# A change to a kernel

A Trainium2 kernel in Tile. Each change is traced through the code before it is run; then its result is given, and at the end why.

## The inputs

From the reference program:

~~~python
D_MODEL = 1024
BATCH = 1
SEQ = 2048
DEPTH = 1
DEC_BATCH = 8
DEC_SEQ = 4
PAST_LEN = 16384
PAGE_SIZE = 128
D_ATT = D_MODEL // 2
N_HEADS_ATT = 8
HEAD_DIM_ATT = D_ATT // N_HEADS_ATT
D_MLSTM = D_MODEL - D_ATT
N_HEADS_MLSTM = 4
HEAD_DIM_MLSTM = D_MLSTM // N_HEADS_MLSTM
D_MIX = D_ATT + D_MLSTM
ROT_DIM = HEAD_DIM_ATT // 4
ROPE_THETA = 500000.0
DILATED_PATTERNS = ((128, 1), (512, 4), (2048, 16))
MAX_WINDOW = 2048
ATT_BLOCK = 128
CONV_WIDTH = 4
MLSTM_CHUNK = 128
EPS = 1e-6
NEG_INF = -1e30
SPLIT_SIZES = (D_ATT, D_ATT, D_ATT, D_ATT,
               D_MLSTM, D_MLSTM, D_MLSTM, D_MLSTM, D_MLSTM, N_HEADS_MLSTM, N_HEADS_MLSTM)
N_IN = sum(SPLIT_SIZES)
kernel_name = 'hymba_dilated_attn_mlstm_decode_step'
_drawn_inputs = setup_inputs
def setup_inputs(seed: int = 0) -> dict:
    key = jax.random.key(seed)
    ks = jax.random.split(key, 20)
    win_buf = min(MAX_WINDOW, PAST_LEN)
    nrm = lambda k, shp: jax.random.normal(k, shp, dtype=jnp.float32)
    return {
        'x_prompt': nrm(ks[0], (BATCH, SEQ, D_MODEL)),
        'x_sample': nrm(ks[1], (DEC_BATCH, DEC_SEQ, D_MODEL)),
        'cache_win_k': nrm(ks[2], (DEPTH, DEC_BATCH, win_buf, N_HEADS_ATT, HEAD_DIM_ATT)),
        'cache_win_v': nrm(ks[3], (DEPTH, DEC_BATCH, win_buf, N_HEADS_ATT, HEAD_DIM_ATT)),
        'state_conv': nrm(ks[4], (DEPTH, DEC_BATCH, CONV_WIDTH - 1, 2 * D_MLSTM)),
        'state_C': 0.1 * nrm(ks[5], (DEPTH, DEC_BATCH, N_HEADS_MLSTM, HEAD_DIM_MLSTM, HEAD_DIM_MLSTM)),
        'state_n': 0.1 * nrm(ks[6], (DEPTH, DEC_BATCH, N_HEADS_MLSTM, HEAD_DIM_MLSTM)),
        'state_m': 0.5 * nrm(ks[7], (DEPTH, DEC_BATCH, N_HEADS_MLSTM)),
        'norm_g': 1.0 + 0.02 * nrm(ks[8], (DEPTH, D_MODEL)),
        'w_in': nrm(ks[9], (DEPTH, D_MODEL, N_IN)) * D_MODEL ** -0.5,
        'conv_w': nrm(ks[10], (DEPTH, CONV_WIDTH, 2 * D_MLSTM)) * CONV_WIDTH ** -0.5,
        'conv_b': 0.02 * nrm(ks[11], (DEPTH, 2 * D_MLSTM)),
        'b_i': 0.1 * nrm(ks[12], (DEPTH, N_HEADS_MLSTM)),
        'b_f': jnp.linspace(3.0, 6.0, N_HEADS_MLSTM, dtype=jnp.float32)[None] + 0.1 * nrm(ks[13], (DEPTH, N_HEADS_MLSTM)),
        'mlstm_norm_g': 1.0 + 0.02 * nrm(ks[14], (DEPTH, D_MLSTM)),
        'w_out': nrm(ks[15], (DEPTH, D_MIX, D_MODEL)) * D_MIX ** -0.5,
        'final_norm_g': 1.0 + 0.02 * nrm(ks[16], (D_MODEL,)),
    }
def setup_inputs(seed=0):
    import zlib
    import numpy as np
    out = dict(_drawn_inputs(seed))
    spreads = {}
    factors = {}
    for name, (base, spread) in spreads.items():
        noise = np.random.default_rng([zlib.crc32(name.encode()), seed]).standard_normal(out[name].shape)
        drawn = base * np.exp(spread * noise) if base else spread * noise
        out[name] = __import__('jax').numpy.asarray(drawn.astype(out[name].dtype))
    for name, factor in factors.items():
        out[name] = (out[name] * factor).astype(out[name].dtype)
    return out
~~~

## The kernel

This version passes the check below. Parts that the changes do not touch are left out, as marked.

~~~python
import math
from contextlib import ExitStack, contextmanager
import numpy as np
import concourse.bass as bass
import concourse.bass_isa as bass_isa
import concourse.tile as tile
from concourse import mybir
F32 = mybir.dt.float32
I32 = mybir.dt.int32
F16 = mybir.dt.float16
BF16 = mybir.dt.bfloat16
AF = mybir.ActivationFunctionType
ALU = mybir.AluOpType
AX = mybir.AxisListType
PSUM = bass.MemoryType.PSUM
DRAM = bass.MemoryType.DRAM
P = 128
S = 2048
NT = S // P
D = 1024
KT = D // P
HA = 8
DA = 64
HB = 4
NB = 8
NTOK = 4
NS = NB * NTOK
WB = 2048
EPS = 1e-6
BIG = 3.0e38
XSC = 1024.0
USC = 2.0 ** -19
PSC = 2.0 ** 14
KLN = -0.5 * math.log(128.0)
ROW = 66
# ... lines 36 to 42 stand in the diff
@contextmanager
# ... lines 44 to 53 stand in the diff
            if e in last:
                G.tc.add_manual_dep(i, last[e].name, dep, reason="in_order")
            last[e] = i
def weight_loads(G, pool, src, n, tags=("wf", "wf")):
    half = KT // 2
    wf = []
    for j, tag in enumerate(tags):
        w = pool.tile([P, half, n], F32, tag=tag, name="wf", bufs=2 if tag == "wf" else 1)
        G.nc.sync.dma_start(out=w, in_=src[:, j * half:(j + 1) * half, :])
        wf.append(w)
    return wf
def absmax(G, mx, wf, j):
    G.nc.vector.tensor_reduce(mx[:, j:j + 1], wf[j // 2][:, j % 2 * 2:j % 2 * 2 + 2], AX.XY, ALU.max, apply_absolute_value=True)
def weight_scale(G, mx, inv, g, rowscale=1.0 / XSC):
# ... lines 68 to 72 left out
    if g is not None:
# ... lines 74 to 77 left out
    if g is not None:
        nc.vector.tensor_scalar(sc, g, sc[:, 0:1], None, ALU.mult)
    nc.vector.tensor_scalar(inv, ar, rowscale, None, ALU.mult)
    return lambda kt: sc[:, 0:1] if g is None else sc[:, kt:kt + 1]
# ... lines 82 to 88 left out
def weights(G, pool, inv, wf, n, g=None, rowscale=1.0 / XSC, sb=None, dst=None, use=None, shared=0):
# ... lines 90 to 92 left out
    for j in range(4):
        absmax(G, mx, wf, j)
    scale = weight_scale(G, mx, inv, g, rowscale)
    for j in range(2):
        ks = slice(j * half, (j + 1) * half)
        if sb is None:
            t = pool.tile([P, 2, half, n], F16, tag="wst", name="wst")
# ... lines 100 to 120 left out
def norm_columns(G, pool, pp, xf, x16, n, tag="", other=None, eng=None, chain=None):
# ... lines 122 to 129 left out
    ps = pp.tile([P, 512], F32, tag="misc", name="ps_ss")
# ... lines 131 to 164 left out
def sample_sum(G, pool, out, ps, sc, n, tag="dhalf"):
# ... lines 166 to 177 left out
class SampleAttention:
    def __init__(self, G, I, O, pool, pp):
        self.G, self.I, self.O, self.pool, self.pp = G, I, O, pool, pp
# ... lines 181 to 196 left out
        G, nc, pool = self.G, self.G.nc, self.pool
        ps = self.pp.tile([P, 512], F32, tag="proj", name="ps_dp", bufs=4)
# ... lines 199 to 214 left out
        G, nc = self.G, self.G.nc
        ps = self.pp.tile([P, 512], F32, tag="proj", name="ps_dm", bufs=4)[:2 * NS]
# ... lines 217 to 227 left out
    def new_rows(self):
        G, nc, O = self.G, self.G.nc, self.O
# ... lines 230 to 234 left out
        mask = self.c32[:, 0:4].unsqueeze(2).broadcast_to([NS, NTOK, HA])
# ... lines 236 to 240 left out
        G, nc = self.G, self.G.nc
# ... lines 242 to 259 left out
        G, nc = self.G, self.G.nc
# ... lines 261 to 273 left out
        G, nc, pool = self.G, self.G.nc, self.pool
# ... lines 275 to 329 left out
        G, nc = self.G, self.G.nc
# ... lines 331 to 346 left out
def phase_a(G, I, O):
# ... lines 348 to 350 left out
    with ExitStack() as st:
        wa = st.enter_context(tc.tile_pool(name="wa", reuse_waits="tile", bufs=1))
        pool = st.enter_context(tc.tile_pool(name="a", reuse_waits="tile", bufs=1))
        pp = st.enter_context(tc.tile_pool(name="ap", reuse_waits="tile", bufs=2, space=PSUM))
# ... lines 355 to 358 left out
        G.rope_p = wa.tile([P, NT, 32], F32, tag="rope_p", name="rope_p")
        G.gates = wa.tile([P, 8, NT], F32, tag="gates", name="gates")
        G.xd = wa.tile([P, KT, 2, NS], F16, tag="xd", name="xd")
# ... lines 362 to 374 left out
        def unit(i, j):
            x16 = x16s[i // 2]
            tok = slice((i % 2) * P, (i % 2 + 1) * P)
            rows = slice(i * P, (i + 1) * P)
            ps = pp.tile([P, 512], F32, tag="proj", name="ps_proj", bufs=4)
# ... lines 380 to 399 left out
            nc.sync.dma_start(out=scr.rearrange("r t e -> t r e")[rows], in_=t16.rearrange("p (r h) e -> p r (h e)", r=4))
            if j:
                o = pool.tile([P, 512], F32, tag="kvout", name="kvout")
                nc.gpsimd.tensor_scalar(o, u, G.isc[:, j:j + 1], 0.0, ALU.mult, ALU.add)
                nc.sync.dma_start(out=O["p_win_k" if j == 1 else "p_win_v"][rows, :], in_=o)
        def gate_unit(i):
            tok = slice((i % 2) * P, (i % 2 + 1) * P)
            pg = pp.tile([P, 512], F32, tag="misc", name="ps_g")
            token_matmuls(nc, pg[:, :8], x16s[i // 2], tok, ghi, glo, slice(0, 8))
            nc.vector.tensor_scalar(G.gates[:, :, i], pg[:, :8], ginv, None, ALU.mult)
        def w_load(j):
            c0 = j * 512 if j < 4 else 4096
            return weight_loads(G, pool, wv[:, :, c0:c0 + 512], 512, ("d_qb", "wst") if j % 2 else ("wf", "wf"))
        def prepare(j, wf):
            weights(G, pool, G.wainv[:, j:j + 1], wf, 512, G.gcol, sb=wp[j], shared=SHARED)
            scales(j)
        def start(xf0, xf1, w0, w1):
            xf, x16, sq, oth, ps, bc = [xf0, xf1], [], [], [], [], []
            for g in range(2):
                x16.append(pool.tile([P, 2, KT, 256], F16, tag="x16", name="x16", bufs=2))
                sq.append(pool.tile([P, 4, 256], F32, tag="sq", name="sq") if g == 0 else pool.tile([P, KT, 256], F32, tag="d_kv", name="sq1", bufs=2)[:, 0:4])
                oth.append(x16[g][:, 1].rearrange("p k t -> p (k t)").bitcast(F32).rearrange("p (k t) -> p k t", k=4))
                ps.append(pp.tile([P, 512], F32, tag="misc", name="ps_ss"))
            def adds(g, eng):
                s = sq[g]
                eng.tensor_tensor(s, s, oth[g], ALU.add)
                eng.tensor_tensor(s[:, 0:2], s[:, 0:2], s[:, 2:4], ALU.add)
                eng.tensor_tensor(s[:, 0], s[:, 0], s[:, 1], ALU.add)
            def root(g):
                for j in range(2):
                    nc.tensor.matmul(ps[g][:, j:j + 1], lhsT=sq[g][:, 0, j * P:(j + 1) * P], rhs=G.ones[:, 0:1], start=True, stop=True)
                y = rsqrt(nc, G.small, ps[g][:, :2], 1.0 / (D * XSC * XSC), 2, P, tag="n", eps=EPS / (XSC * XSC), eng=nc.gpsimd)
# ... lines 432 to 442 left out
            nc.scalar.activation(sq[0], xf0[:, 0:4], AF.Square)
            nc.vector.tensor_tensor(oth[0], xf0[:, 4:8], xf0[:, 4:8], ALU.mult)
            adds(0, nc.vector)
            absmax(G, mx[0], w0, 0)
            root(0)
            for j in range(1, 4):
                absmax(G, mx[0], w0, j)
# ... lines 450 to 462 stand in the diff
                    nc.scalar.activation(hi0[:, kt + 1], wk(kt + 1), AF.Copy, scale=scale(kt + 1))
                if kt % 2 == 0 and c < 3:
                    scaled(0, cut(c + 1))
                low_part(G, lo0[:, kt], wk(kt), scale(kt), hi0[:, kt], kt in ONPOOL)
                if kt % 2 == 0:
                    rest(0, cut(c))
            for j in range(WM):
# ... lines 470 to 475 left out
            for j in range(WM, 4):
# ... lines 477 to 493 left out
        nc.vector.tensor_reduce(gm, G.gcol, AX.X, ALU.max, apply_absolute_value=True)
        nc.gpsimd.partition_all_reduce(G.gmax, gm, P, bass_isa.ReduceOp.max)
        w0 = w_load(0)
        xf1, w1 = x_load(1, "d_kv"), w_load(1)
        constants_in(G, I)
# ... lines 499 to 511 stand in the diff
                nc.sync.dma_start(out=xs, in_=I["xsT"].rearrange("(kt p) t -> p kt t", p=P))
                norm_columns(G, pool, pp, xs, G.xd.rearrange("p k a t -> p a k t"), NS, tag="s")
            for i in range(4):
                unit(i, j)
# ... lines 516 to 519 left out
        SA = SampleAttention(G, I, O, pool, pp)
        for j in range(5):
            SA.project(j, hi[j], lo[j])
        pg = pp.tile([P, 512], F32, tag="misc", name="ps_gs")
        sample_matmuls(nc, pg[:2 * NS, :8], G.xd, ghi, glo, slice(0, 8))
# ... lines 525 to 528 left out
        for i in range(4, NT):
            if i % 2 == 0 and i // 2 + 1 < 8:
                xprep(i // 2 + 1)
            for j in range(5 if i < NT - LATE else 3):
                unit(i, j)
            gate_unit(i)
            if i <= 9:
                j = i - 4
                if j < 4:
                    wf = weight_loads(G, pool, wv[:, :, 2048 + j * 512:2560 + j * 512], 512)
                    weights(G, pool, G.cinv[:, j:j + 1], wf, 512, G.gcol, dst=G.w_scr[j], use=SA.mlstm_part(j))
                else:
                    wf = weight_loads(G, pool, wo[:, :, (j - 4) * 512:(j - 3) * 512], 512)
                    weights(G, pool, G.cinv[:, j:j + 1], wf, 512, None, rowscale=1.0, dst=G.w_scr[j])
# ... lines 543 to 546 left out
            elif i < 13:
                SA.values(2 * i - 20)
                SA.values(2 * i - 19)
            elif i < 15:
                SA.values(i - 7)
                if i == 14:
                    SA.finish()
        attention_tiles(G)
        pair_loads(G, 0)
        cuts = [pool.tile([P, 4, 512], F32, tag="wf", name=n, bufs=2).rearrange("p a c -> p (a c)") for n in ("gt", "sgt")]
        bank = lambda: pp.tile([P, 512], F32, tag="misc", name="gp")
        phase_gates(G, O, cuts[0], bank)
        sample_gates(G, I, O, cuts[1], bank)
        late = [(i, j) for i in range(NT - LATE, NT) for j in (3, 4)]
        for n, (i, j) in enumerate(late):
            unit(i, j)
            if n == 3:
                stacks(G, 0, G.stk, lambda: pp.tile([P, 512], F32, tag="misc", name="ps_k").bitcast(F16))
def attention_tiles(G):
    t0, t1 = (G.wq.tile([P, 8192], F16, tag=f"wa{j}", name=n) for j, n in enumerate(("qn", "kn")))
    G.qn = t0[:, 0:4096].rearrange("p (i h e) -> p i h e", i=NT, h=2)
    G.kn = t1[:, 0:6144].rearrange("p (i h e) -> p i h e", i=NT, h=2)
    G.stk = [t0[:, 4096:4096 + S], t0[:, 4096 + S:], t1[:, 6144:]]
def pair_loads(G, pr):
    for dst, src in ((G.qn, G.q_scr), (G.kn, G.k_scr)):
        G.nc.sync.dma_start(out=dst.rearrange("p i h e -> p i (h e)"), in_=src[pr].rearrange("(i p) e -> p i e", p=P))
def stacks(G, h, dst, bank):
    nc = G.nc
    n = 0
    for d, src, c0 in zip(dst, (G.qn, G.kn, G.kn), (0, 0, DA)):
        for half in range(2):
            ps = bank()
            for j in range(8):
                nc.tensor.transpose(out=ps[:, j * P:(j + 1) * P], in_=src[:, half * 8 + j, h, c0:c0 + P], identity=G.idh)
            if n % 3 == 1:
                nc.vector.tensor_copy(d[:, half * 1024:(half + 1) * 1024], ps)
            else:
                nc.scalar.activation(d[:, half * 1024:(half + 1) * 1024], ps, AF.Copy)
            n += 1
def cutter(T):
    at = 0
    def cut(name, shape):
# ... lines 589 to 591 left out
        x = T[:shape[0], at - n:at]
        return x if len(shape) == 2 else x.rearrange("p (a b) -> p a b", a=shape[1])
    return cut
def phase_gates(G, O, T, pt):
    nc = G.nc
    t = cutter(T)
    if True:
        i_t, f_t = G.gates[:, 0:4, :], G.gates[:, 4:8, :]
        nc.vector.tensor_tensor(G.gates, G.gates, G.gbias.unsqueeze(2).broadcast_to([P, 8, NT]), ALU.add)
        ab, lf, ic = t("gab", [P, 4, NT]), t("glf", [P, 4, NT]), t("gic", [P, 4, NT])
# ... lines 602 to 604 left out
        nc.scalar.activation(ab, ab, AF.Ln, bias=1.0)
# ... lines 606 to 649 left out
def sample_gates(G, I, O, T, pt):
    nc = G.nc
    t = cutter(T)
    if True:
# ... lines 654 to 660 left out
        nc.scalar.activation(ab, ab, AF.Ln, bias=1.0)
# ... lines 662 to 676 left out
        last = t("last", [HB, NB])
        nc.vector.tensor_copy(last, m[:, :, NTOK - 1])
        nc.sync.dma_start(out=O["s_mT"], in_=last)
        rows = t("rows", [HB, 2, NS])
# ... lines 681 to 698 left out
class SampleMLSTM:
    def __init__(self, G, I, O, T, pool, pp):
        self.G, self.I, self.O, self.pool, self.pp = G, I, O, pool, pp
        at = 0
        def cut(n, rows=P, back=None):
# ... lines 704 to 712 left out
        self.cv = four(cut(8 * NB * 3))
# ... lines 714 to 716 left out
        self.qk = cut(8 * NS).rearrange("p (c r) -> p c r", c=8)
# ... lines 718 to 720 left out
        self.qi = heads(cut(HB * NS))
# ... lines 722 to 724 left out
    def ps(self, name):
        return self.pp.tile([P, 512], F32, tag="d", name=name)
    def prepare(self):
        G, I, nc = self.G, self.I, self.G.nc
        pre, d, th, tmp, cv, qk, qi, bm, Dm = self.pre, self.d, self.th, self.tmp, self.cv, self.qk, self.qi, self.bm, self.Dm
        nc.sync.dma_start(out=cv.rearrange("p c b j -> p (c b j)"), in_=I["state_convT"])
        nc.sync.dma_start(out=self.u.rearrange("t (j c) -> t j c", j=2), in_=G.dm_u[0:2].rearrange("j t c -> t j c"))
        nc.sync.dma_start(out=self.sn[0].rearrange("p b h -> p (b h)"), in_=I["state_nT"])
        nc.sync.dma_start(out=bm, in_=I["c_block"])
        nc.sync.dma_start(out=Dm, in_=G.sg_scr[0].partition_broadcast(NS))
        nc.sync.dma_start(out=qi, in_=G.sg_scr[1].partition_broadcast(P))
        nc.sync.dma_start(out=self.v[:, :, 0:128], in_=G.dm_u[2].rearrange("t (h d) -> t h d", h=HB))
        nc.gpsimd.memset(self.v[:, :, 128:129], 1.0)
        nc.gpsimd.tensor_copy(pre[:, :, :, 0:3], cv)
        ps = self.ps("ps_du")
        for ct in range(8):
            nc.tensor.transpose(out=ps[:, ct * NS:(ct + 1) * NS], in_=self.u[:, ct * P:(ct + 1) * P], identity=G.idf[:NS, :NS])
        nc.vector.tensor_copy(pre[:, :, :, 3:7], ps[:, 0:8 * NS].rearrange("p (c b t) -> p c b t", c=8, b=NB))
        nc.gpsimd.tensor_copy(cv, pre[:, :, :, 4:7])
        nc.sync.dma_start(out=self.O["s_convT"], in_=cv.rearrange("p c b j -> p (c b j)"))
        col = lambda j: G.cw[:, :, j].unsqueeze(2).unsqueeze(3).broadcast_to([P, 8, NB, NTOK])
        nc.gpsimd.tensor_tensor(d, pre[:, :, :, 0:4], col(0), ALU.mult)
        nc.gpsimd.tensor_tensor(d, d, col(4), ALU.add)
        for j in range(1, 4):
            nc.gpsimd.tensor_tensor(tmp, pre[:, :, :, j:j + 4], col(j), ALU.mult)
            nc.gpsimd.tensor_tensor(d, d, tmp, ALU.add)
        nc.scalar.activation(th, d, AF.Tanh)
        nc.gpsimd.tensor_tensor(th, th, d, ALU.mult)
        nc.gpsimd.tensor_tensor(qk, *(x.rearrange("p c b j -> p c (b j)") for x in (th, d)), ALU.add)
        nc.gpsimd.tensor_tensor(qi, qi, qk[:, 0:4], ALU.mult)
        nc.gpsimd.tensor_tensor(Dm, Dm, bm[:, 0:NS].unsqueeze(1).broadcast_to([NS, HB, NS]), ALU.add)
        ps, pk = self.ps("ps_ds"), self.ps("ps_dk")
        for h in range(HB):
            nc.scalar.activation(Dm[:, h], Dm[:, h], AF.Exp, scale=-1.0, bias=G.scols[:, 0, h:h + 1])
            nc.tensor.matmul(ps[:NS, h * NS:(h + 1) * NS], lhsT=qk[:, 4 + h], rhs=qk[:, h], start=True, stop=True)
        for h in range(HB):
            nc.tensor.transpose(out=pk[:NS, h * P:(h + 1) * P], in_=qk[:, 4 + h], identity=G.idf)
        nc.vector.tensor_tensor(self.W, ps[:NS, 0:HB * NS].rearrange("p (h t) -> p h t", h=HB), Dm, ALU.mult)
        for h in range(HB):
            hs = slice(h * P, (h + 1) * P)
            nc.scalar.activation(self.kw[:, hs], pk[:NS, hs], AF.Copy, scale=G.scols[:, 1, h:h + 1])
        self.load(0)
# ... lines 767 to 770 left out
    def store(self, b):
        self.G.nc.sync.dma_start(out=self.O["s_C"][b].rearrange("h d e -> d h e"), in_=self.C[b % 2][:, :, 0:128])
    def state(self, b):
        G, nc, v = self.G, self.G.nc, self.v
# ... lines 775 to 779 left out
        rows = slice(b * NTOK, (b + 1) * NTOK)
        nc.gpsimd.tensor_scalar(self.kz, self.kw, self.bm[:, NS + b:NS + b + 1], 0.0, ALU.mult, ALU.add)
        num = self.num
        for a in range(2):
            pn = self.ps("ps_dn")[:NTOK, 0:2 * 129].rearrange("p (h e) -> p h e", h=2)
            for j in range(2):
                h = 2 * a + j
                nc.tensor.matmul(pn[:, j], lhsT=self.W[:, h, rows], rhs=v[:, h], start=True, stop=False)
                nc.tensor.matmul(pn[:, j], lhsT=self.qi[:, h, rows], rhs=Cb[:, h], start=False, stop=True)
            nc.scalar.activation(num[:, 2 * a:2 * a + 2], pn, AF.Copy)
        nc.sync.dma_start(out=G.dm_num[rows], in_=num)
# ... lines 791 to 797 left out
    def finish(self):
        self.store(NB - 1)
        self.G.nc.sync.dma_start(out=self.O["s_nT"], in_=self.sn[1].rearrange("p b h -> p (b h)"))
def phase_b(G, I, O, dT):
    nc, tc = G.nc, G.tc
    with ExitStack() as st:
        pool = st.enter_context(tc.tile_pool(name="b", reuse_waits="tile", bufs=2))
        G.mask = pool.tile([P, 2 * P], F32, tag="mask", name="mask", bufs=1)
        nc.sync.dma_start(out=G.mask, in_=I["c_mask"])
        pps = st.enter_context(tc.tile_pool(name="bps", reuse_waits="tile", bufs=2, space=PSUM))
        ppt = st.enter_context(tc.tile_pool(name="bpt", reuse_waits="tile", bufs=2, space=PSUM))
        ppo = st.enter_context(tc.tile_pool(name="bpo", reuse_waits="tile", bufs=2, space=PSUM))
        ppk = st.enter_context(tc.tile_pool(name="bpk", reuse_waits="tile", bufs=1, space=PSUM))
        ppd = st.enter_context(tc.tile_pool(name="bpd", reuse_waits="tile", bufs=1, space=PSUM))
        def loads(pr):
            L = Ctx()
            L.pr = pr
            if pr:
                pair_loads(G, pr)
            L.v = [pool.tile([P, 16, 2, 130], F16, tag=f"v{j}", name=f"v{j}", bufs=1) for j in (2, 1, 0)][::-1]
            vs = G.v_scr[pr]
            nc.sync.dma_start(out=L.v[2].rearrange("p s h e -> p (s h e)"), in_=vs.rearrange("(u r) e -> u (r e)", r=16))
            nc.sync.dma_start(out=L.v[1].rearrange("p (b r) h e -> p b (r h e)", b=4), in_=vs.rearrange("(b u r) e -> u b (r e)", b=4, r=4))
            nc.sync.dma_start(out=L.v[0].rearrange("p s h e -> p s (h e)"), in_=vs.rearrange("(i p) e -> p i e", p=P))
            L.o = [pool.tile([P, 16, 2, ROW], F32, tag=f"o{j}", name=f"o{j}", bufs=1) for j in range(3)]
            return L
        def units(st):
# ... lines 825 to 827 left out
            def unit(a, slot, v, r, b, chunks):
                keys = slice((b + 1 - len(chunks)) * P, (b + 1) * P)
                own = slice(b * P, (b + 1) * P)
                if r is None:
# ... lines 832 to 842 left out
        def batches(us):
            cur, width = [], 0
            for u in us:
                w = P * len(u[4])
                if width + w > 512:
                    yield cur
# ... lines 849 to 851 left out
            yield cur
# ... lines 853 to 857 left out
        def flush(L, h, ob):
# ... lines 859 to 865 left out
        def head(L, h):
            st = G.stk if h == 0 else [pool.tile([P, S], F16, tag=f"st{j}", name=f"st{j}", bufs=1) for j in range(3)]
            if L.pr or h:
                stacks(G, h, st, lambda: ppk.tile([P, 1024], F16, tag="pk", name="ps_k"))
            ob = Obank()
            for nb, batch in enumerate(batches(units(st))):
# ... lines 872 to 903 left out
                for (a, s, q, k, vc) in batch:
# ... lines 905 to 909 left out
                    for j, vi in enumerate(vc):
                        V = L.v[a][:, vi, h, :]
                        cs = slice(c * P, (c + 1) * P)
                        first, last = j == 0, j == len(vc) - 1
# ... lines 914 to 921 left out
        G.first = Ctx()
# ... lines 923 to 930 left out
        for pr in range(4):
            L = loads(pr)
# ... lines 933 to 948 left out
            A = G.att_scr
# ... lines 950 to 954 left out
def rsqrt(nc, pool, x, mul, n, rows=P, tag="rq", eps=EPS, eng=None):
# ... lines 956 to 971 left out
def run(steps):
    while True:
        try:
            next(steps)
        except StopIteration as e:
            return e.value
class Mixer:
    def __init__(self, G, pool):
        self.G, self.pool, self.other = G, pool, pool
# ... lines 981 to 985 left out
    def qk(self, *a):
# ... lines 987 to 992 left out
        G, nc, cw, tail = self.G, self.G.nc, self.G.cw, self.tail
# ... lines 994 to 1027 left out
    def v_steps(self, x16, tok, bank):
        G, nc = self.G, self.G.nc
        v = self.pool.tile([P, HB, 129], F32, tag="cv", name="cv", bufs=2)
        nc.vector.memset(v[:, :, 128:129], 1.0)
        ps = bank("ps_v")
        yield from token_steps(nc, ps, x16, tok, G.wb[2][:, 0], G.wb[2][:, 1], slice(0, 512))
        nc.scalar.activation(v[:, :, 0:128], ps.rearrange("p (h d) -> p h d", h=HB), AF.Copy, scale=G.cinv[:, 2:3])
        return v
    def gate_steps(self, x16, tok, bank):
        G, nc = self.G, self.G.nc
        og = self.pool.tile([P, HB, P], F32, tag="og", name="og", bufs=2)
        ps = bank("ps_og")
        yield from token_steps(nc, ps, x16, tok, G.wb[3][:, 0], G.wb[3][:, 1], slice(0, 512))
        nc.scalar.activation(og.rearrange("p h d -> p (h d)"), ps, AF.Tanh, scale=self.hinv[:, 3:4])
        return og
def phase_c(G, I, O):
    nc, tc = G.nc, G.tc
    with ExitStack() as st:
        pool = st.enter_context(tc.tile_pool(name="c", reuse_waits="tile", bufs=1))
        one = st.enter_context(tc.tile_pool(name="c1", reuse_waits="tile", bufs=1))
        pp = st.enter_context(tc.tile_pool(name="cp", reuse_waits="tile", bufs=2, space=PSUM))
        wo = [G.wq.tile([P, 2, KT, 512], F16, tag=f"wa{j}", name=f"wo{j}") for j in range(2)]
        G.mix.other = pool
# ... lines 1051 to 1053 left out
        def proj(name="ps_c"):
            return pp.tile([P, 512], F32, tag="proj", name=name)
        def x_load(g):
            if g % 2 == 0:
                x16 = G.early_x
            else:
                x16 = pool.tile([P, 2, KT, 256], F16, tag="cx", name="cx")
            nc.sync.dma_start(out=x16.rearrange("p a k t -> p (a k t)"), in_=G.x_scr[g])
            return x16
        def loads(c):
            rows = slice(c * P, (c + 1) * P)
            T = Ctx()
            T.z = pool.tile([P, 2, 512], F32, tag="z", name="z", bufs=2)
            nc.sync.dma_start(out=T.z.rearrange("p a c -> p (a c)"), in_=G.z_scr[rows, :])
            T.A = pool.tile([P, 3, HA, ROW], F32, tag="wf", name="A", bufs=2)
            nc.sync.dma_start(out=T.A.rearrange("p a (r h) e -> p (a r) (h e)", r=4), in_=G.att_scr.rearrange("a r t e -> t (a r) e")[rows])
            return T
        def gate_rows(c, T):
            gr = G.g_scr.rearrange("a (h c) t -> a c h t", h=HB)
            T.Mb = pool.tile([P, HB, P], F32, tag="Mb", name="Mb")
            nc.sync.dma_start(out=T.Mb, in_=gr[0, c].partition_broadcast(P))
            if c:
                T.qi = pool.tile([P, HB, P], F32, tag="qi", name="qi")
                nc.sync.dma_start(out=T.qi, in_=gr[1, c].partition_broadcast(P))
# ... lines 1078 to 1085 stand in the diff
            mlstm(c, T, qk, tok, v, og, gz[:, 1], y)
            return y
        def project_out(c, T, y):
            rows = slice(c * P, (c + 1) * P)
            ym, yh, yl = split_y(y, P)
            yt = pool.tile([P, 2, KT, P], F16, tag="yt", name="yt")
            for j, src in enumerate((yh, yl)):
                pt = pp.tile([P, 1024], F16, tag="yt", name="ps_yt", bufs=1)
                for kt in range(KT):
                    nc.tensor.transpose(out=pt[:, kt * P:(kt + 1) * P], in_=src[:, kt * P:(kt + 1) * P], identity=G.idh)
                if j:
# ... lines 1097 to 1102 stand in the diff
                token_matmuls(nc, ps, yt, slice(0, P), ohi[j], olo[j], slice(0, 512))
                cs = slice(j * 512, (j + 1) * 512)
# ... lines 1105 to 1111 stand in the diff
            nc.vector.tensor_scalar(ym[:, 0:1], ym[:, 0:1], 1e-15, 2.0 ** -14, ALU.max, ALU.mult)
            nc.vector.reciprocal(ym[:, 1:2], ym[:, 0:1])
            yh = pool.tile([P, D], F16, tag="yh", name="yh")[:n]
            yl = pool.tile([P, D], F16, tag="yl", name="yl")[:n]
            nc.scalar.activation(yh, y, AF.Copy, scale=ym[:, 1:2])
            nc.vector.scalar_tensor_tensor(yl, y, ym[:, 1:2], yh, ALU.mult, ALU.subtract)
# ... lines 1118 to 1124 stand in the diff
        def gates(z, t, gn):
            nc.scalar.activation(t, z, AF.Tanh)
            nc.vector.scalar_tensor_tensor(z, t, 1.0, z, ALU.add, ALU.mult)
            return nc.gpsimd.tensor_tensor(z[:, 1], z[:, 1], gn, ALU.mult)
        def head_norm(hs, nq, en, gz, y, junk, n):
            t4 = G.small.tile([P, HB], F32, tag="t4", name="t4")[:n]
            ss = G.small.tile([P, HB], F32, tag="s4", name="s4")[:n]
# ... lines 1132 to 1135 left out
            for h in range(HB):
                nc.scalar.activation(junk[:, h], hs[:, h], AF.Square, accum_out=ss[:, h:h + 1])
            nc.vector.tensor_tensor(ss, ss, nq, ALU.mult)
            nc.vector.tensor_tensor(ss, ss, nq, ALU.mult)
            r = rsqrt(nc, G.small, ss, 1.0 / P, HB, n, tag="mr")
            nc.vector.tensor_tensor(r, r, nq, ALU.mult)
            for h in range(HB):
                nc.vector.scalar_tensor_tensor(y[:, 512 + h * P:512 + (h + 1) * P], hs[:, h], r[:, h:h + 1], gz[:, h * P:(h + 1) * P], ALU.mult, ALU.mult)
        def mlstm(c, T, qk, tok, v, og, gz, y):
            Mb = T.Mb
            if c:
                qi = T.qi
                for h in range(HB):
                    nc.gpsimd.tensor_tensor(qi[:, h], qi[:, h], qk[h][:, tok], ALU.mult)
            nc.gpsimd.tensor_tensor(Mb, Mb, big.unsqueeze(1).broadcast_to([P, HB, P]), ALU.add)
            ps = pp.tile([P, 512], F32, tag="st", name="ps_st")
            pk = pp.tile([P, 512], F32, tag="st", name="ps_kt")
            for h in range(HB):
                nc.scalar.activation(Mb[:, h], Mb[:, h], AF.Exp, scale=-1.0, bias=G.gcols[:, 0, h * NT + c:h * NT + c + 1])
                nc.tensor.matmul(ps[:, h * P:(h + 1) * P], lhsT=qk[4 + h][:, tok], rhs=qk[h][:, tok], start=True, stop=True)
            for h in range(HB):
                nc.tensor.transpose(out=pk[:, h * P:(h + 1) * P], in_=qk[4 + h][:, tok], identity=G.idf)
# ... lines 1158 to 1160 left out
            for h in range(HB):
                nc.scalar.activation(kw[:, h], pk[:, h * P:(h + 1) * P], AF.Copy, scale=G.gcols[:, 1, h * NT + c:h * NT + c + 1])
            nq = G.small.tile([P, HB], F32, tag="nq", name="nq")
            hs = pool.tile([P, HB, P], F32, tag="hs", name="hs")
            Cn = pool.tile([P, HB, 129], F32, tag="C", name="C", bufs=2)
            Co = state.get("C")
            for a in range(2):
                pn = pp.tile([P, 2, 129], F32, tag="num", name="ps_num", bufs=3)
# ... lines 1169 to 1185 left out
            head_norm(hs, nq, en, gz, y, W.rearrange("p (h t) -> p h t", h=HB), P)
# ... lines 1187 to 1207 left out
        def sample_mix():
            num = G.mix.pool.tile([P, HB, 129], F32, tag="cv", name="dnum", bufs=2)[:NS]
            nc.sync.dma_start(out=num, in_=G.dm_num)
            og = G.mix.pool.tile([P, HB, P], F32, tag="og", name="dog", bufs=2)[:NS]
            nc.sync.dma_start(out=og.rearrange("p h d -> p (h d)"), in_=G.dm_u[3])
            nc.scalar.activation(og, og, AF.Tanh, scale=0.5)
            z = pool.tile([P, 2, 512], F32, tag="z", name="dz", bufs=2)[:NS]
            nc.sync.dma_start(out=z.rearrange("p a c -> p (a c)"), in_=G.zs_scr)
            y = pool.tile([P, D], F32, tag="wf", name="dy", bufs=2)[:NS]
            gates(z, y.rearrange("p (a c) -> p a c", a=2), gn[:NS])
            nq = G.small.tile([P, HB], F32, tag="nq", name="dnq")[:NS]
            hs = pool.tile([P, HB, P], F32, tag="hs", name="dhs")[:NS]
            kw = pool.tile([P, HB, P], F32, tag="kw", name="dkw")[:NS]
            nc.vector.tensor_copy(nq, num[:, :, 128])
            nc.vector.scalar_tensor_tensor(hs, og, 1.0, num[:, :, 0:128], ALU.add, ALU.mult)
            head_norm(hs, nq, G.scols[:, 2], z[:, 1], y, kw, NS)
# ... lines 1224 to 1227 left out
        def sample_out(y):
            ym, yh, yl = split_y(y, NS)
            yt = pool.tile([P, KT, 2, NS], F16, tag="yt", name="dyt")
            pt = pp.tile([P, KT, 2, NS], F16, tag="yt", name="ps_dyt", bufs=1)
            for j, src in enumerate((yh, yl)):
# ... lines 1233 to 1238 stand in the diff
                ps = proj()
                sample_matmuls(nc, ps[:2 * NS], yt, ohi[j], olo[j], slice(0, 512))
                cs = slice(j * 512, (j + 1) * 512)
                yi = G.small.tile([P, 1], F32, tag="yi", name="dyi")
                nc.vector.tensor_tensor(yi[:NS], ym[:, 0:1], inv[:NS, 4 + j:5 + j], ALU.mult)
                t = pool.tile([P, 512], F32, tag="W", name="dh2")[:NS]
# ... lines 1245 to 1251 stand in the diff
        gn = one.tile([P, 512], F32, tag="gn", name="gn")
        nc.sync.dma_start(out=gn, in_=I["mlstm_norm_g"].partition_broadcast(P))
        L = loads(0)
        gate_rows(0, L)
        for j in range(2):
            nc.sync.dma_start(out=wo[j], in_=G.w_scr[4 + j])
        residual(0, L)
        fg = one.tile([P, D], F32, tag="fg", name="fg")
        nc.sync.dma_start(out=fg, in_=I["final_norm_g"].partition_broadcast(P))
        prev = None
        vs, ogs = G.first.v, G.first.og
        for i in range(2):
            half = slice(i * P, (i + 1) * P)
            if len(vs) < i + 1:
# ... lines 1266 to 1272 stand in the diff
                qk_next = []
            if 1 <= c < NT - 1:
                half = slice((c + 1) % 2 * P, ((c + 1) % 2 + 1) * P)
                vs.append(G.mix.v(xg[(c + 1) // 2], half, proj))
                ogs.append(G.mix.gate(xg[(c + 1) // 2], half, proj))
            if c // 2 + 1 < NT // 2:
                half = c % 2 * 4
                qk_next += G.mix.qk(c // 2 + 1, xg[c // 2 + 1], proj, range(half, half + 4))
            if c % 2 and c // 2 + 2 < NT // 2:
# ... lines 1282 to 1301 stand in the diff
        nc.sync.dma_start(out=O["p_nT"], in_=C[:, :, 128])
def body(tc, I, O, dbg=None):
    nc = tc.nc
    G = Ctx()
    G.nc, G.tc = nc, tc
    with ExitStack() as st:
        const = st.enter_context(tc.tile_pool(name="const", reuse_waits="tile", bufs=1))
        G.small = st.enter_context(tc.tile_pool(name="small", reuse_waits="tile", bufs=2))
        dram = st.enter_context(tc.tile_pool(name="scr", bufs=1, space=DRAM))
        G.q_scr = dram.tile([4, S, 256], F16, tag="q_scr", name="q_scr")
        G.k_scr = dram.tile([4, S, 384], F16, tag="k_scr", name="k_scr")
        G.v_scr = dram.tile([4, S, 260], F16, tag="v_scr", name="v_scr")
        G.z_scr = dram.tile([S, 1024], F32, tag="z_scr", name="z_scr")
        G.x_scr = dram.tile([8, P, 2 * KT * 256], F16, tag="x_scr", name="x_scr")
        G.att_scr = dram.tile([3, 4, S, 2 * ROW], F32, tag="att_scr", name="att_scr")
        G.w_scr = dram.tile([6, P, 2, KT, 512], F16, tag="w_scr", name="w_scr")
        G.ds_scr = dram.tile([3, NS, 512], F32, tag="ds_scr", name="ds_scr")
        G.zs_scr = dram.tile([NS, 1024], F32, tag="zs_scr", name="zs_scr")
        G.as_scr = dram.tile([NS, 512], F32, tag="as_scr", name="as_scr")
        G.dm_u = dram.tile([4, NS, 512], F32, tag="dm_u", name="dm_u")
        G.dm_num = dram.tile([NS, HB, 129], F32, tag="dm_num", name="dm_num")
        G.dm_scr = dram.tile([2, NS, HA], F32, tag="dm_scr", name="dm_scr")
        G.sg_scr = dram.tile([2, HB, NS], F32, tag="sg_scr", name="sg_scr")
        G.sd_scr = dram.tile([HB, NB], F32, tag="sd_scr", name="sd_scr")
        G.g_scr = dram.tile([2, 64, P], F32, tag="g_scr", name="g_scr")
        G.d_scr = dram.tile([64, 1], F32, tag="d_scr", name="d_scr")
        def cst(name, shape, dt=F32):
            return const.tile(shape, dt, tag=name, name=name)
        rows = (WB - NTOK) // 4
        G.bulk = [(O["s_win_" + n][b, j * rows:(j + 1) * rows], I["cache_win_" + n][b, NTOK + j * rows:NTOK + (j + 1) * rows])
                  for b in range(NB) for n in ("k", "v") for j in range(4)]
        G.ones = cst("ones", [P, P])
        nc.vector.memset(G.ones, 1.0)
        G.gcol, G.gmax, G.cw = cst("norm_g", [P, KT]), cst("gmax", [P, 1]), cst("cw", [P, 8, 5])
        G.idf, G.idh = cst("c_id", [P, P]), cst("idh", [P, P], F16)
        G.whinv = cst("whinv", [P, 5])
        G.wainv = cst("wainv", [P, 5])
        G.cinv = cst("cinv", [P, 6])
        G.isc = cst("isc", [P, 5])
        G.ncqk = cst("ncqk", [P, 1])
        G.gates_s = cst("gates_s", [NS, 8])
        G.scols = cst("scols", [NS, 3, HB])
        G.sdec = cst("sdec", [P, HB * NB])
        G.gcols = cst("gcols", [P, 3, 64])
        G.decay = cst("decay", [P, 64])
        G.gbias = cst("gbias", [P, 8])
        nc.scalar.preload_act_table_set("natural_log_exp_and_others")
        G.wq = st.enter_context(tc.tile_pool(name="wq", reuse_waits="tile", bufs=1))
        phase_a(G, I, O)
        wb = st.enter_context(tc.tile_pool(name="wb", reuse_waits="tile", bufs=1))
        dT = wb.tile([P, 4096], F32, tag="wb3", name="dT")
        G.wb = [wb.tile([P, 2, KT, 512], F16, tag=f"wb{j}", name=f"wb{j}") for j in range(3)]
        G.wb_last = lambda: wb.tile([P, 2, KT, 512], F16, tag="wb3", name="wb3")
        G.early_x = wb.tile([P, 2, KT, 256], F16, tag="early_x", name="early_x")
        G.mix = Mixer(G, st.enter_context(tc.tile_pool(name="mix", reuse_waits="tile", bufs=1)))
        phase_b(G, I, O, dT)
        phase_c(G, I, O)
        if dbg:
            dbg(G, O)
# ... lines 1361 to 1368 left out
def constants():
    rp = _rope_table(np.arange(S)).reshape(NT, P, 32).transpose(1, 0, 2)
    t = np.arange(P)
    prev = np.where(t[:, None] <= t[None, :], 0.0, -BIG)
    own = np.where(t[None, :] <= t[:, None], 0.0, -BIG)
    mask = np.concatenate([prev, own], axis=1).astype(np.float32)
# ... lines 1375 to 1378 left out
    sidx, tok = np.arange(NTOK)[None, :], (r % NTOK)[:, None]
    d32 = np.concatenate([np.where(sidx <= tok, 0.0, -BIG), np.where(sidx < tok, 1.0, np.where(sidx == tok, 3.0, 0.0)), np.eye(NS)], axis=1).astype(np.float32)
# ... lines 1381 to 1384 left out
    return {"c_dmask": dmask, "c_d32": d32, "c_block": block, "c_rope_s": rs, "c_causal": causal, "c_rope_p": rp, "c_mask": mask, "c_id": np.eye(P, dtype=np.float32)}
def host_layout(a):
    c = np.ascontiguousarray
    x = c(a["x_prompt"]).reshape(S, D)
    r = {
        "xT": c(x.T),
        "w_in": c(a["w_in"]).reshape(D, -1),
        "norm_g": c(c(a["norm_g"]).reshape(KT, P).T),
# ... lines 1393 to 1409 left out
OUTS = {
# ... lines 1411 to 1425 left out
def kernel(**inputs):
# ... lines 1427 to 1430 left out
    I = {n: nc.dram_tensor(n, a.shape, mybir.dt.from_np(a.dtype), kind="ExternalInput").ap() for n, a in arrays.items()}
    O = {n: nc.dram_tensor(n, s, F32, kind="ExternalOutput").ap() for n, s in OUTS.items()}
# ... lines 1433 to 1452 left out
~~~

## The check

Each version is built for the chip and then run in the instruction-level simulator with its race detector on. The run must end, and the outputs must be finite and agree with the reference within bounds. A version can fail by a data race, a semaphore race, a deadlock, NaN or inf, wrong values, a read of memory that it has not written, or a refusal by the build. The simulator fills memory that was never written with NaN and refuses most reads of bytes that still belong to an earlier tile. Tile gives a tile its slot at its first write; tiles of one tag take their slots in the order in which the code first writes them, while other ready work may be reordered; a deadlock over slots is found when the kernel is built.

## Change 1, to the kernel above

~~~diff
--- before.py
+++ after.py
@@ -36,7 +36,11 @@
 LATE = 3
 SHARED = 2
 NV, NO = 2, 0
-PRE, RT, ONPOOL, PADD, WM = 0, 4, (), True, 2
+IA = 1
+HOLD = NT - 2
+TAIL = []
+JK = 12
+PRE, RT, ONPOOL, PADD, WM = -1, 4, (7,), True, 1
 POOL_OF = (1, 2)
 class Ctx:
     pass
@@ -44,10 +48,10 @@
 def in_order(G, *engines):
     traced = G.nc.cur_bb.bb.instructions
     before = traced[-1]
-    yield
+    last = {}
+    yield last
     start = next(k for k in reversed(range(len(traced))) if traced[k] is before) + 1
     dep = mybir.DependencyInfo(mybir.DependencyClass.NoSync, mybir.DependencyReason.DATA)
-    last = {}
     for i in traced[start:]:
         e = i.engine
         if e in engines:
@@ -450,13 +454,17 @@
             scale = weight_scale(G, mx[0], G.wainv[:, 0:1], G.gcol)
             nc.scalar.activation(sq[1], xf1[:, 0:4], AF.Square)
             cut = lambda c: slice(2 * c, 2 * c + 2)
+            def prepare_adds():
+                nc.scalar.activation(oth[1], xf1[:, 4:8], AF.Square)
+                adds(1, nc.gpsimd if PADD else nc.vector)
+            if PRE < 0:
+                prepare_adds()
             nc.scalar.activation(hi0[:, 0], wk(0), AF.Copy, scale=scale(0))
             scaled(0, cut(0))
             for kt in range(KT):
                 c = kt // 2
                 if kt == PRE:
-                    nc.scalar.activation(oth[1], xf1[:, 4:8], AF.Square)
-                    adds(1, nc.gpsimd if PADD else nc.vector)
+                    prepare_adds()
                 if kt == RT:
                     root(1)
                 if kt + 1 < KT:
@@ -499,13 +507,17 @@
         nc.sync.dma_start(out=G.rope_p, in_=I["c_rope_p"])
         wf = [w0, w1]
         engines = [mybir.EngineType.DVE, mybir.EngineType.Activation, mybir.EngineType.Pool]
-        with in_order(G, *engines):
+        with in_order(G, *engines) as last:
             start(xf0, xf1, w0, w1)
         for j in range(5):
             if j < 3:
                 wf.append(w_load(j + 2))
             if 0 < j < 4:
-                prepare(j + 1, wf[j + 1])
+                if j == 1 and IA:
+                    with tc.issue_after(last[mybir.EngineType.DVE]):
+                        prepare(j + 1, wf[j + 1])
+                else:
+                    prepare(j + 1, wf[j + 1])
             if j == 4:
                 weights(G, pool, ginv, weight_loads(G, pool, wv[:, :, 4608:4616], 8), 8, G.gcol, sb=wg)
                 xs = pool.tile([P, KT, NS], F32, tag="xs", name="xs")
@@ -1078,8 +1090,9 @@
         def residual(c, T):
             T.x = pool.tile([P, D], F32, tag="xn", name="xn", bufs=2)
             nc.sync.dma_start(out=T.x, in_=I["x"][c * P:(c + 1) * P, :])
-        def gated(c, T, qk, tok, v, og):
-            y = pool.tile([P, D], F32, tag="y", name="y")
+        def gated(c, T, qk, tok, v, og, y=None):
+            if y is None:
+                y = pool.tile([P, D], F32, tag="y", name="y")
             gz = T.z
             bulk(G, 3, gates(gz, y.rearrange("p (a c) -> p a c", a=2), gn))
             merge(T.A, gz[:, 0], y)
@@ -1097,6 +1110,7 @@
                     nc.vector.tensor_copy(yt[:, j].rearrange("p k t -> p (k t)"), pt)
                 else:
                     nc.scalar.activation(yt[:, j].rearrange("p k t -> p (k t)"), pt, AF.Copy)
+            yield
             x = T.x
             for j in range(2):
                 ps = proj("ps_out")
@@ -1105,7 +1119,7 @@
                 yi = G.small.tile([P, 1], F32, tag="yi", name="yi")
                 nc.vector.tensor_tensor(yi, ym[:, 0:1], inv[:, 4 + j:5 + j], ALU.mult)
                 nc.vector.scalar_tensor_tensor(x[:, cs], ps, yi, x[:, cs], ALU.mult, ALU.add)
-            final_norm(x, yh, O["y_prompt"][rows, :], P)
+            final_norm(x, T.z.rearrange("p a c -> p (a c)") if c > JK else yh.bitcast(BF16), O["y_prompt"][rows, :], P)
         def split_y(y, n):
             ym = G.small.tile([P, 2], F32, tag="ym", name="ym")[:n]
             nc.vector.tensor_reduce(ym[:, 0:1], y, AX.X, ALU.max, apply_absolute_value=True)
@@ -1118,7 +1132,7 @@
             return ym, yh, yl
         def final_norm(x, junk, out, n):
             ss = G.small.tile([P, 1], F32, tag="fss", name="fss")[:n]
-            nc.scalar.activation(junk.bitcast(BF16), x, AF.Square, accum_out=ss)
+            nc.scalar.activation(junk, x, AF.Square, accum_out=ss)
             rs = rsqrt(nc, G.small, ss, 1.0 / D, 1, n, tag="fr")
             nc.vector.scalar_tensor_tensor(x, x, rs, fg[:n], ALU.mult, ALU.mult)
             nc.sync.dma_start(out=out, in_=x)
@@ -1233,6 +1247,7 @@
                 for kt in range(KT):
                     nc.tensor.transpose(out=pt[:, kt, j], in_=src[:, kt * P:(kt + 1) * P], identity=G.idh[:NS, :NS])
             nc.vector.tensor_copy(yt, pt)
+            yield
             x = pool.tile([P, D], F32, tag="wf", name="dx", bufs=2)[:NS]
             nc.sync.dma_start(out=x, in_=I["xs"])
             for j in range(2):
@@ -1245,7 +1260,7 @@
                 nc.scalar.activation(t, ps[NS:2 * NS], AF.Copy)
                 nc.vector.tensor_tensor(t, t, ps[:NS], ALU.add)
                 nc.vector.scalar_tensor_tensor(x[:, cs], t, yi[:NS], x[:, cs], ALU.mult, ALU.add)
-            final_norm(x, yh, O["y_sample"], NS)
+            final_norm(x, yh.bitcast(BF16), O["y_sample"], NS)
         xg = [G.early_x, x_load(1)]
         big = one.tile([P, P], F32, tag="big", name="big")
         nc.sync.dma_start(out=big, in_=I["c_causal"])
@@ -1266,7 +1281,7 @@
                 vs.append(G.mix.v(G.early_x, half, proj))
             if len(ogs) < i + 1:
                 ogs.append(G.mix.gate(G.early_x, half, proj))
-        for c in range(NT):
+        for c in range(NT - 1):
             tok = slice((c % 2) * P, (c % 2 + 1) * P)
             if c % 2 == 0:
                 qk = qk_next if c else G.first.qk
@@ -1282,20 +1297,33 @@
                 xg.append(x_load(c // 2 + 2))
             if c + 1 < NT:
                 Ln = loads(c + 1)
+            if c == 3:
+                run(sample)
             if prev is not None:
-                project_out(*prev)
-            if c + 1 < NT:
+                next(prev)
+                if c < HOLD:
+                    run(prev)
+                    residual(c + 1, Ln)
+            else:
                 residual(c + 1, Ln)
             y = gated(c, L, qk, tok, vs[c], ogs[c])
-            prev = (c, L, y)
+            if c == HOLD:
+                break
+            prev = project_out(c, L, y)
             if c == 1:
                 ys = sample_mix()
             elif c == 2:
-                sample_out(ys)
+                sample = sample_out(ys)
+                next(sample)
             L = Ln
-            if c + 1 < NT:
-                gate_rows(c + 1, L)
-        project_out(*prev)
+            gate_rows(c + 1, L)
+        gate_rows(NT - 1, Ln)
+        with in_order(G, *TAIL):
+            yl = gated(NT - 1, Ln, qk, slice(P, 2 * P), vs[NT - 1], ogs[NT - 1], G.early_x.rearrange("p a k t -> p (a k t)").bitcast(F32)[:, :D])
+            run(prev)
+            residual(NT - 1, Ln)
+            run(project_out(HOLD, L, y))
+            run(project_out(NT - 1, Ln, yl))
         nc.sync.dma_start(out=O["p_convT"], in_=G.mix.tail.rearrange("p a b -> p (a b)"))
         C = state["C"]
         nc.sync.dma_start(out=O["p_C"].rearrange("h d e -> d h e"), in_=C[:, :, 0:128])
~~~

### Trace

1. The hunks, in order.
 - Constants: `PRE` becomes -1, `ONPOOL` (7,), `WM` 1; `IA`, `HOLD` = 14, `TAIL` = [] and `JK` = 12 are new.
 - `in_order` yields its `last` dict, filled on exit.
 - `start`: the second half's squares and `adds(1, ...)` move ahead of the `kt` loop (tiles `sq`, `oth`).
 - `prepare(2, ...)` is traced under `tc.issue_after(last[DVE])`.
 - `gated` may receive its `y`.
 - `project_out` and `sample_out` become generators, each with one `yield` after the transposes' copy (tags `yh`, `yl`, `yt`, `xn`, `wf`, `W`).
 - `final_norm` takes a ready junk view; for c > 12 it is `T.z`.
 - The main loop runs to `NT - 1`, runs the second half of the sample at c == 3, breaks at c == 14, and a tail handles chunk 15 with `early_x` as `y`.

2. `in_order`. Is `last` populated when `last[mybir.EngineType.DVE]` is read? The `with` block has exited before the `for j in range(5)` loop, and the dict is the same object that `last[e] = i` fills. `start` issues DVE work such as `absmax`, so the key exists. The new edges point from later traced instructions to an earlier one, and those edges alone do not oppose program order. With `TAIL` empty no engine matches, so no edge is added. Closed.

3. `PRE = -1`. `prepare_adds()` runs before the loop and `kt == PRE` never fires, so it runs exactly once. `root(1)` at `kt == 4` reads `sq[1]` after the adds. `adds(1, nc.gpsimd)` touches SBUF views only, which GPSIMD may access. `oth[1]` is written by the square before the add reads it. Closed.

4. Junk views. `T.z` is [P, 2, 512] F32, flattened to [P, 1024], matching `x`. `yh.bitcast(BF16)` is [P, 1024] for the prompt and [NS, 1024] for the sample. Each is a ScalarE output in SBUF. For the prompt, `T.z` of c = 13, 14, 15 was last used in that chunk's `gated`, which precedes its `final_norm`. Closed.

5. `xn`, bufs=2. x0 is loaded before the loop, x1 at c = 0. At c = 1 `run(prev)` finishes chunk 0 before `residual(2)`. At c = 13 chunk 12 finishes before `residual(14)`. At c = 14 no residual is made; in the tail `run(prev)` finishes chunk 13, then `residual(15)` takes its slot. Never more than two live. Closed.

6. Tail `y`. `early_x` is [P, 2, 8, 256] F16 = 4096 F16 = 2048 F32 per partition, so `[:, :D]` fits. Group 7 is odd, and `x_load` puts odd groups in `cx`; the last group in `early_x` is 6, chunks 12 and 13. Its reads in `v`/`gate`/`qk` are traced earlier and Tile tracks the tile's write-after-read. Chunk 14's `y` stays in tag `y` until `project_out(HOLD, L, y)`, and chunk 15 does not ask for that tag. Closed.

7. Tag `wf` in pool `c`, `bufs=2`. Writers: `T.A` in `loads`, `dy` in `sample_mix`, `dx` in `sample_out`. First writes in code order by the new loop:
 - before the loop A0; c = 0: A1; c = 1: A2, then `dy`;
 - c = 2: A3 by `loads(3)`;
 - c = 3: A4 by `Ln = loads(c + 1)`, then `dx` by `run(sample)`, since `if c == 3:` stands after the loads.
 Before the change `dx` came at c = 2, right after A3 and before A4.

8. Do A3 and A4 find slots? Before A3 the two slots hold A2 and `dy`. A2 ends with `gated(2)`; `dy` ends with the sample's `split_y`, run by `next(sample)` at c = 2. Neither needs A3 or A4. So A3 and A4 occupy both slots. `dx` must therefore wait for A3 or A4 to be released. A4 ends in `gated(4)`, A3 in `gated(3)`, where `merge(T.A, gz[:, 0], y)` consumes it.

9. Can `gated(3)` reach its merge while `dx` has not been loaded? It takes `y = pool.tile([P, D], F32, tag="y", name="y")`; pool `c` has `bufs=1`. `gates(gz, y...)` first writes y(3), and the merge takes the gated `gz` and y. y(3) thus needs y(2) released.
 The last readers of y(2) are in `split_y(y, P)` of chunk 2, reached at c = 3 by `next(prev)`: `nc.scalar.activation(yh, y, ...)` and the `yl` instruction, which reads `y` and `yh`.

10. Can chunk 2's `yh` be written? `yh = pool.tile([P, D], F16, tag="yh", name="yh")[:n]` also has one slot. Its previous holder is the sample's `yh`, first written at c = 2 by `next(sample)`. That tile has a later accessor: `final_norm(x, yh.bitcast(BF16), O["y_sample"], NS)`, after the yield. There `nc.scalar.activation(junk, x, AF.Square, accum_out=ss)` writes the sample's `yh` and reads `x`, which is `dx`. The sample's `yh` is not released before `dx` has been loaded and summed.

11. The chain by hand: `dx` load → release of A3 → merge of chunk 3 → slot of y(3) → release of y(2) → `yh` of chunk 2 → release of the sample's `yh` → the sample's `final_norm` → `dx` load. It closes on itself. A4 offers no exit, since chunk 4 lies beyond chunk 3. Might reordering place `dx` ahead of A4? Tiles of one tag are first written in code order, so no. Might `merge` copy A out without y? Its body is left out; the printed call gives A and gated z as inputs and y as the destination, and `gates` must write y before that z exists.

12. Did the old order close this? At c = 2 `dx` was requested after A2, `dy` and A3. `gated(2)` had already been traced, and `dy` ends in the sample's own `split_y`, so both A3 and `dx` had slots. Chunk 2's `split_y` came after the whole sample. The cycle comes with the move of `run(sample)`.

13. Remaining: `yt` is held by the sample across the yield, but its `sample_matmuls` do not wait for `dx`; `W` is held by `dh2` until `dx` arrives, while A3's merge precedes chunk 3's `mlstm`. Neither adds an independent fault.

14. Weighing: the slot cycle over `wf`, `y` and `yh` exists on every schedule, since each edge is a one- or two-slot tag with code-order first writes. The rest closed. The forecast is a deadlock over slots, found when the kernel is built.

Verdict before the run: it deadlocks (chance of passing: 5 in 100).

### Result

The version deadlocked.

~~~text
DeadlockException: Deadlock detected!
Tile cx_14670 (needed by I-14671, InstDMACopy from kernel.py::1073) is waiting for a slot of tag 'cx' (without tag= or offset=, a tile's tag is its name) of pool 'c' (bufs=1); all of that tag's slots are held by cx_12897.
Tile y_13074 (needed by I-13075, InstActivation from kernel.py::1140) is waiting for a slot of tag 'y' (without tag= or offset=, a tile's tag is its name) of pool 'c' (bufs=1); all of that tag's slots are held by y_12553.
Tile Mb_13184 (needed by I-13185, InstDMACopy from kernel.py::1086) is waiting for a slot of tag 'Mb' (without tag= or offset=, a tile's tag is its name) of pool 'c' (bufs=1); all of that tag's slots are held by Mb_12690.
Tile qi_13186 (needed by I-13187, InstDMACopy from kernel.py::1089) is waiting for a slot of tag 'qi' (without tag= or offset=, a tile's tag is its name) of pool 'c' (bufs=1); all of that tag's slots are held by qi_12692.
Tile dx_12903 (needed by I-12904, InstDMACopy from kernel.py::1252) is waiting for a slot of tag 'wf' of pool 'c' (bufs=2); all of that tag's slots are held by A_12446, A_12901.
Tile cv_13188 (needed by I-13189, InstMemset from kernel.py::1043) is waiting for a slot of tag 'cv' (without tag= or offset=, a tile's tag is its name) of pool 'mix' (bufs=2); all of that tag's slots are held by cv_12241, cv_12694.
Tile xn_13072 (needed by I-13073, InstDMACopy from kernel.py::1092) is waiting for a slot of tag 'xn' (without tag= or offset=, a tile's tag is its name) of pool 'c' (bufs=2); all of that tag's slots are held by xn_12075, xn_12551.
Tile z_13391 (needed by I-13392, InstDMACopy from kernel.py::1079) is waiting for a slot of tag 'z' (without tag= or offset=, a tile's tag is its name) of pool 'c' (bufs=2); all of that tag's slots are held by z_12444, z_12899.
[cut]
~~~

## Trying a fix

Steps 7 to 11 found it: `dx_12903` waits for `wf`, whose slots `A_12446` and `A_12901` are A3 and A4, while `y_13074`, chunk 3's `y`, waits for `y_12553`, chunk 2's. The cut message lists no `yh`. `dx` must come before A4, as before the change.

~~~diff
--- before.py
+++ after.py
@@ -1296,8 +1296,8 @@
             if c % 2 and c // 2 + 2 < NT // 2:
                 xg.append(x_load(c // 2 + 2))
+            if c == 3:
+                run(sample)
             if c + 1 < NT:
                 Ln = loads(c + 1)
-            if c == 3:
-                run(sample)
             if prev is not None:
                 next(prev)
~~~

The `wf` order becomes A2, `dy`, A3, `dx`, A4, so `dx` takes a slot that A2 or `dy` frees and the sample's `yh` ends before chunk 2 needs it. No tile or space is added. The sample's `proj` still follows chunk 3's left-out `qk` work, a small risk. In the tail z15 waits for z13, the junk of `final_norm` for chunk 13, which can run before `gated(15)`. A pass is likely. Chance of passing: 86 in 100.

The patched version passed the check.

The run confirms that, with `run(sample)` ahead of `Ln = loads(c + 1)`, every tile finds its slot and the outputs agree; the patched version was not run on a chip. It does not prove any hunk alone. The patch cures the fault and keeps the split at the `yield`. It gives up placing chunk 4's loads ahead of the sample's second half. Moving the `dx` tile and its load before the `yield` is another place to mend.

## Why change 1 failed

The rule that decides is that tiles of one tag are first written in code order, each waiting for a free slot of that tag; the check's description gives it. Before the change the sample ran whole at c == 2, so `dx` came after A3 and before A4, and the sample's `yh` had ended before chunk 2's `split_y` asked for that single slot.

On a chip. The build stops while the instructions are being ordered, so no program exists and nothing reaches a chip.

The trace in hindsight. Steps 7 to 11 decided it and hold: the `wf` order A3, A4, `dx` and the return path through `y` and `yh`. The `yh` edge rests on the code and not on a printed line of the message. Step 11 leaned on the left-out body of `merge`, resting on its printed arguments. Step 14 is too wide where it calls each edge a tag's slot: the edges from chunk 3's merge to its `y`, and from the sample's `final_norm` to the `dx` load, are data dependences. The cycle stands all the same.

Step 4 did not ask whether loads(15) can get a `z` slot while chunk 13's `T.z` awaits its `final_norm` in the tail. By the printed code that `final_norm` reads nothing that `loads(15)` or `gated(15)` writes. Its `proj` tiles come after those of chunk 15's `v` and `gate`, which do not use z15. The patched version was built and passed with this order, so no cycle lies there. The early squares, the `xn` count and the `early_x` view of steps 3, 5 and 6 were in the same passing run, which tested them together and none alone.

To carry over. When a routine is split by a `yield` and its second half runs later, list each tile it keeps across the pause and each tile it first writes afterwards, then check in code order whether the slots that the second half needs are all held by tiles whose release waits for the kept ones. Such a holder may have been written before the pause, as A3 was, or during it, as A4 was.
